# A change to a kernel

A Trainium2 kernel in Tile. Each change is traced through the code before it is run; then its result is given, and at the end why.

## The inputs

From the reference program:

~~~python
D_MODEL = 2048
BATCH = 1
SEQ = 256
DEPTH = 1
SSM_EXPAND = 2
D_INNER = SSM_EXPAND * D_MODEL
SSM_HEAD_DIM = 64
SSM_HEADS = D_INNER // SSM_HEAD_DIM
SSM_GROUPS = 8
SSM_HEADS_PER_GROUP = SSM_HEADS // SSM_GROUPS
SSM_STATE = 128
SSM_CONV = 4
SSM_CHUNK = 256
D_XBC = D_INNER + 2 * SSM_GROUPS * SSM_STATE
ATTN_HEAD_DIM = 128
ATTN_HEADS = D_MODEL // ATTN_HEAD_DIM
D_ATTN = ATTN_HEADS * ATTN_HEAD_DIM
MOBA_BLOCK = 256
MOBA_TOPK = 3
MOBA_QCHUNK = 32
REL_BUCKETS = 32
REL_MAX_DIST = 128
D_FF = 5632
FFN_CONV = 3
EPS = 1e-6
IN_SPLITS = (D_INNER, D_XBC, SSM_HEADS, D_ATTN, D_ATTN, D_ATTN, 2 * D_MODEL)
D_IN_PROJ = sum(IN_SPLITS)
kernel_name = "hybrid_ssd_moba_convffn"
_drawn_inputs = setup_inputs
def setup_inputs(seed: int = 0) -> dict:
    key = jax.random.key(seed)
    ks = jax.random.split(key, 24)
    f32 = jnp.float32
    def nrm(k, shape, scale):
        return jax.random.normal(k, shape, f32) * scale
    dt0 = jnp.exp(jax.random.uniform(ks[5], (DEPTH, SSM_HEADS), f32, math.log(1e-3), math.log(1e-1)))
    return {
        "x": nrm(ks[0], (BATCH, SEQ, D_MODEL), 1.0),
        "attn_norm_w": 1.0 + nrm(ks[1], (DEPTH, D_MODEL), 0.02),
        "w_in": nrm(ks[2], (DEPTH, D_MODEL, D_IN_PROJ), D_MODEL ** -0.5),
        "b_gate": nrm(ks[3], (DEPTH, 2 * D_MODEL), 0.02),
        "ssm_conv_w": nrm(ks[4], (DEPTH, SSM_CONV, D_XBC), SSM_CONV ** -0.5),
        "ssm_conv_b": nrm(ks[6], (DEPTH, D_XBC), 0.02),
        "ssm_dt_bias": dt0 + jnp.log(-jnp.expm1(-dt0)),
        "ssm_a_log": jnp.log(jax.random.uniform(ks[7], (DEPTH, SSM_HEADS), f32, 1.0, 16.0)),
        "ssm_d": 1.0 + nrm(ks[8], (DEPTH, SSM_HEADS), 0.1),
        "ssm_norm_w": 1.0 + nrm(ks[9], (DEPTH, D_INNER), 0.02),
        "q_norm_w": 1.0 + nrm(ks[10], (DEPTH, ATTN_HEAD_DIM), 0.02),
        "k_norm_w": 1.0 + nrm(ks[11], (DEPTH, ATTN_HEAD_DIM), 0.02),
        "rel_bias": nrm(ks[12], (REL_BUCKETS, ATTN_HEADS), 0.5),
        "w_ssm_out": nrm(ks[13], (DEPTH, D_INNER, D_MODEL), D_INNER ** -0.5),
        "w_attn_out": nrm(ks[14], (DEPTH, D_ATTN, D_MODEL), D_ATTN ** -0.5),
        "w_out": nrm(ks[15], (DEPTH, D_MODEL, D_MODEL), D_MODEL ** -0.5),
        "ffn_norm_w": 1.0 + nrm(ks[16], (DEPTH, D_MODEL), 0.02),
        "w_up": nrm(ks[17], (DEPTH, D_MODEL, 2 * D_FF), D_MODEL ** -0.5),
        "ffn_conv_w": nrm(ks[18], (DEPTH, FFN_CONV, 2 * D_FF), FFN_CONV ** -0.5),
        "ffn_conv_b": nrm(ks[19], (DEPTH, 2 * D_FF), 0.02),
        "w_down": nrm(ks[20], (DEPTH, D_FF, D_MODEL), D_FF ** -0.5),
    }
def setup_inputs(seed=0):
    import zlib
    import numpy as np
    out = dict(_drawn_inputs(seed))
    spreads = {}
    factors = {'attn_norm_w': 3.18,
     'b_gate': 8.0,
     'ssm_conv_b': 3.889,
     'ssm_norm_w': 5.463,
     'q_norm_w': 8.0,
     'k_norm_w': 8.0,
     'ffn_norm_w': 4.356,
     'ffn_conv_b': 4.303,
     'ssm_d': 42.442}
    for name, (base, spread) in spreads.items():
        noise = np.random.default_rng([zlib.crc32(name.encode()), seed]).standard_normal(out[name].shape)
        drawn = base * np.exp(spread * noise) if base else spread * noise
        out[name] = __import__('jax').numpy.asarray(drawn.astype(out[name].dtype))
    for name, factor in factors.items():
        out[name] = (out[name] * factor).astype(out[name].dtype)
    return out
~~~

## The kernel

This version passes the check below.

~~~python
import math
import numpy as np
import concourse.bass as bass
import concourse.tile as tile
from concourse import mybir
F32 = mybir.dt.float32
F32R = mybir.dt.float32r
AF = mybir.ActivationFunctionType
ALU = mybir.AluOpType
MUL, ADD, SUB, MAX, MIN = ALU.mult, ALU.add, ALU.subtract, ALU.max, ALU.min
DM, T, DI, G, NS, H, HD, DFF = 2048, 256, 4096, 8, 128, 16, 128, 5632
KT = DM // 128
DXBC = DI + 2 * G * NS
NFF = DFF // 128
EPS = 1e-6
LN_EXP = "natural_log_exp_and_others"
NEG = -1.0e30
REL_BUCKETS, REL_MAX_DIST = 32, 128
_SMALL = {}
def _small_layout():
    off = 0
    for name, n in (("attn_w", 16), ("ffn_w", 16), ("b_gate", 32), ("conv_w", 192), ("conv_b", 48),
                    ("ssm_norm", 32), ("ssm_d", 32), ("qn", 1), ("kn", 1), ("dt_bias", 1), ("a_log", 1),
                    ("fconv_w", 264), ("fconv_b", 88), ("ident", 128), ("tri", 128)):
        _SMALL[name] = (off, n)
        off += n
    return off
NSMALL = _small_layout()
def _onehot():
    u = np.arange(384)
    dist = 255 - u
    n = np.maximum(dist, 0)
    max_exact = REL_BUCKETS // 2
    nf = np.maximum(n, 1).astype(np.float32)
    large = max_exact + (np.log(nf / np.float32(max_exact)) / np.float32(math.log(REL_MAX_DIST / max_exact))
                         * np.float32(REL_BUCKETS - max_exact)).astype(np.int32)
    large = np.minimum(large, REL_BUCKETS - 1)
    b = np.where(n < max_exact, n, large)
    oh = np.zeros((REL_BUCKETS + 1, 384), np.float32)
    oh[b[:256], u[:256]] = 1.0
    oh[REL_BUCKETS, 256:] = 1.0
    return oh
def _cm(w, c0, n):
    k = w.shape[0] // 128
    v = w[:, c0:c0 + n * 128].reshape(k, 128, n, 128).transpose(2, 1, 0, 3)
    return np.ascontiguousarray(v).reshape(n, 128, k * 128)
def _tm(w, c0, n):
    v = w[:, c0:c0 + n * 256].reshape(2, 8, 128, n, 256).transpose(3, 0, 2, 1, 4)
    return np.ascontiguousarray(v).reshape(n * 2, 128, 2048)
def _col(v):
    return v.reshape(-1, 128).T
def host_layout(a):
    x = np.asarray(a["x"])[0]
    w_in = np.asarray(a["w_in"])[0]
    zo, xo = 0, DI
    dto = DI + DXBC
    qo = dto + 64
    ko, vo, go = qo + DM, qo + 2 * DM, qo + 3 * DM
    z, xs = _cm(w_in, zo, 32), _cm(w_in, xo, 32)
    bm, cm = _cm(w_in, xo + DI, 8), _cm(w_in, xo + DI + G * NS, 8)
    wssd = np.stack([np.concatenate([z[4 * g:4 * g + 4], xs[4 * g:4 * g + 4], bm[g:g + 1], cm[g:g + 1]])
                     for g in range(G)])
    wq, wk = _tm(w_in, qo, 8), _tm(w_in, ko, 8)
    wdt = np.ascontiguousarray(w_in[:, dto:dto + 64].reshape(16, 128, 64).transpose(1, 0, 2)).reshape(128, 1024)
    wso = np.asarray(a["w_ssm_out"])[0].reshape(4, 8, 128, 8, 2, 128).transpose(0, 3, 2, 4, 1, 5)
    wd = np.asarray(a["w_down"])[0]
    cw = np.asarray(a["ssm_conv_w"])[0].reshape(4, 48, 128).transpose(2, 1, 0).reshape(128, 192)
    fw = np.asarray(a["ffn_conv_w"])[0].reshape(3, 88, 128).transpose(2, 1, 0).reshape(128, 264)
    parts = {
        "attn_w": _col(np.asarray(a["attn_norm_w"])[0]), "ffn_w": _col(np.asarray(a["ffn_norm_w"])[0]),
        "b_gate": _col(np.asarray(a["b_gate"])[0]), "conv_w": cw, "conv_b": _col(np.asarray(a["ssm_conv_b"])[0]),
        "ssm_norm": _col(np.asarray(a["ssm_norm_w"])[0]),
        "ssm_d": _col(np.repeat(np.asarray(a["ssm_d"])[0], 64)),
        "qn": np.asarray(a["q_norm_w"])[0][:, None], "kn": np.asarray(a["k_norm_w"])[0][:, None],
        "dt_bias": np.tile(np.asarray(a["ssm_dt_bias"])[0], 2)[:, None],
        "a_log": np.tile(np.asarray(a["ssm_a_log"])[0], 2)[:, None],
        "fconv_w": fw, "fconv_b": _col(np.asarray(a["ffn_conv_b"])[0]),
        "ident": np.eye(128, dtype=np.float32), "tri": np.triu(np.ones((128, 128), np.float32)),
    }
    small = np.concatenate([parts[n] for n in _SMALL], axis=1)
    assert small.shape == (128, NSMALL)
    rel = np.concatenate([np.asarray(a["rel_bias"]), np.full((1, H), NEG, np.float32)], axis=0)
    return {
        "xT": np.ascontiguousarray(x.T.reshape(16, 128, T).transpose(1, 0, 2)),
        "small": np.ascontiguousarray(small),
        "rel": np.ascontiguousarray(rel), "onehot": _onehot(),
        "wv": _tm(w_in, vo, 8),
        "wqk": np.ascontiguousarray(np.stack([wq.reshape(8, 2, 128, 2048), wk.reshape(8, 2, 128, 2048)], axis=1)),
        "wga": _cm(w_in, go + DM, 16), "wgs": _cm(w_in, go, 16),
        "wao": _cm(np.asarray(a["w_attn_out"])[0], 0, 16),
        "wdt": wdt, "wssd": wssd,
        "wso": np.ascontiguousarray(wso).reshape(4, 8, 128, 2048),
        "wout": _cm(np.asarray(a["w_out"])[0], 0, 16),
        "wup": _cm(np.asarray(a["w_up"])[0], 0, 88),
        "wd0": _cm(wd[:2048], 0, 16), "wd1": _cm(wd[2048:4096], 0, 16), "wd2": _cm(wd[4096:], 0, 16),
    }
class Spread:
    def __init__(self):
        self.work = []
    def add(self, gen, units):
        self.work.append([list_steps(gen), units])
    def tick(self):
        for w in self.work:
            n = -(-len(w[0]) // max(w[1], 1))
            for f in w[0][:n]:
                for g in (f if isinstance(f, list) else [f]):
                    g()
            w[0] = w[0][n:]
            w[1] -= 1
        self.work = [w for w in self.work if w[0]]
    def flush(self):
        while self.work:
            for w in self.work:
                w[1] = 1
            self.tick()
def list_steps(steps):
    return list(steps)
def build(nc, d, out):
    with tile.TileContext(nc) as tc:
        _body(tc, nc, d, out)
def _body(tc, nc, d, out):
    V, S, PE = nc.vector, nc.scalar, nc.tensor
    import contextlib
    ctx = contextlib.ExitStack()
    base = ctx.enter_context(tc.tile_pool(name="base", bufs=1))
    dram = ctx.enter_context(tc.tile_pool(name="dram", bufs=1, space=bass.MemoryType.DRAM))
    psum = ctx.enter_context(tc.tile_pool(name="psum", bufs=4, space=bass.MemoryType.PSUM))
    def unit(src, n=2048, before=None):
        raw = base.tile([128, 2048], F32, name="wraw", bufs=3)
        if before is None:
            nc.sync.dma_start(raw[:, :n], src)
        parts = []
        for c in range(2):
            hi = base.tile([128, 1024], F32R, name="whi", bufs=3)
            lo = base.tile([128, 1024], F32R, name="wlo", bufs=3)
            m = n // 2 if before is None else n // 4
            for i in range(0, n // 2, m):
                s = slice(c * n // 2 + i, c * n // 2 + i + m)
                if before is not None:
                    nc.sync.dma_start(raw[:, s], src[:, s])
                    before(2 * c + i // m)
                S.activation(hi[:, i:i + m], raw[:, s], AF.Copy)
                V.tensor_tensor(lo[:, i:i + m], raw[:, s], hi[:, i:i + m].bitcast(F32), op=SUB)
            parts.append((hi, lo))
        return parts
    def mm_tile():
        return psum.tile([128, 512], F32, name="mm", bufs=4)
    def c_tile():
        return psum.tile([128, 512], F32, name="cc", bufs=4)
    def cm_chunk(ps, part, xh, xl, k0, nk, first, last):
        hi, lo = part
        for k in range(nk):
            w = hi[:, k * 128:(k + 1) * 128]
            PE.matmul(ps, w, xh[:, k0 + k], start=first and k == 0, stop=False)
            PE.matmul(ps, w, xl[:, k0 + k], start=False, stop=False)
        for k in range(nk):
            PE.matmul(ps, lo[:, k * 128:(k + 1) * 128], xh[:, k0 + k], start=False, stop=last and k == nk - 1)
    def cm_unit(src, xh, xl, nk=16):
        parts = unit(src, nk * 128)
        ps = mm_tile()[:, :T]
        for c in range(2):
            cm_chunk(ps, parts[c], xh, xl, c * nk // 2, nk // 2, c == 0, c == 1)
        return ps
    def mm3(ps, ah, al, bh, bl, first=True, last=True):
        PE.matmul(ps, ah, bh, start=first, stop=False)
        PE.matmul(ps, ah, bl, start=False, stop=False)
        PE.matmul(ps, al, bh, start=False, stop=last)
    small = base.tile([128, NSMALL], F32, name="small")
    aw = base.tile([128, KT], F32, name="aw")
    rx = base.tile([128, 2], F32, name="rx")
    rx2 = base.tile([128, 2, 2], F32, name="rx2")
    base.tile([128, 232], F32, name="pad0")
    nc.sync.dma_start(aw, d["small"][:, _SMALL["attn_w"][0]:_SMALL["attn_w"][0] + KT])
    xs_slot = lambda name: base.tile([128, 8192], F32, name=name, tag="s32", bufs=3)
    def r32(name):
        t = base.tile([128, 2, 16, T], F32R, name=name, tag="s32", bufs=3)
        return t, t[:, 0], t[:, 1]
    _, hph, hpl = r32("hp")
    xt_full = xs_slot("xt")
    xt = xt_full[:, :16 * T].rearrange("p (k t) -> p k t", t=T)
    sq = xt_full[:, 16 * T:].rearrange("p (k t) -> p k t", t=T)
    S.preload_act_table_set(LN_EXP)
    nc.sync.dma_start(xt[:, 0:2], d["xT"][:, 0:2])
    def sm(name, i=0, n=1, rows=slice(0, 128)):
        o, _ = _SMALL[name]
        return small[rows, o + i:o + i + n]
    ident = sm("ident", 0, 128)
    ones = base.tile([128, 128], F32, name="ones")
    nc.gpsimd.memset(ones, 1.0)
    onesr = base.tile([128, 128], F32R, name="onesr")
    nc.gpsimd.memset(onesr.bitcast(F32), 1.0)
    def all_sum(pool, v, out, name, **kw):
        t = pool.tile([128, 2, T], F32R, name=name, **kw)
        S.activation(t[:, 0], v, AF.Copy)
        V.tensor_tensor(t[:, 1], v, t[:, 0].bitcast(F32), op=SUB)
        ps = c_tile()
        PE.matmul(ps.rearrange("p (a t) -> p a t", t=T), onesr, t, start=True, stop=True)
        S.activation(out, ps[:, T:], AF.Copy)
        V.tensor_tensor(out, ps[:, :T], out, op=ADD)
    def hp_split(k):
        S.activation(hph[:, k], xt[:, k], AF.Copy, scale=aw[:, k:k + 1])
        V.scalar_tensor_tensor(hpl[:, k], xt[:, k], aw[:, k:k + 1], hph[:, k].bitcast(F32), op0=MUL, op1=SUB)
    def rsq(pool, v, shape, name, bufs=1):
        return rsq_in(v, pool.tile(shape, F32, name=name + "_l", bufs=bufs),
                      pool.tile(shape, F32, name=name + "_r", bufs=bufs))
    def rsq_in(v, l, r):
        S.activation(l, v, AF.Ln)
        S.activation(r, l, AF.Exp, scale=-0.5)
        V.tensor_tensor(l, r, r, op=MUL)
        V.scalar_tensor_tensor(l, l, -0.5, v, op0=MUL, op1=MUL)
        V.scalar_tensor_tensor(r, l, 1.5, r, op0=ADD, op1=MUL)
        return r
    rb = base.tile([128, T], F32, name="rb")
    base.tile([128, 16], F32, name="pad1")
    def x_squares():
        for c in range(4):
            S.activation(sq[:, 4 * c:4 * c + 4], xt[:, 4 * c:4 * c + 4], AF.Square)
        for c in range(1, 4):
            V.tensor_tensor(sq[:, 0:4], sq[:, 0:4], sq[:, 4 * c:4 * c + 4], op=ADD)
        V.tensor_tensor(sq[:, 0:2], sq[:, 0:2], sq[:, 2:4], op=ADD)
        V.tensor_tensor(sq[:, 0], sq[:, 0], sq[:, 1], op=ADD)
    def x_stats(pool):
        pc = c_tile()
        for tt in range(2):
            PE.matmul(pc[:, tt:tt + 1], sq[:, 0, tt * 128:(tt + 1) * 128], ones[:, 0:1], start=True, stop=True)
        vb = pool.tile([128, T], F32, name="xvb")
        all_sum(pool, sq[:, 0], vb, "xsp")
        v = pool.tile([128, 2], F32, name="xv")
        V.tensor_scalar(v, pc[:, 0:2], 1.0 / DM, EPS, op0=MUL, op1=ADD)
        V.tensor_copy(rx, rsq(pool, v, [128, 2], "xc"))
        V.tensor_tensor(v, rx, rx, op=MUL)
        for h in range(2):
            V.tensor_scalar(rx2[:, :, h], v, 1.0 / HD, None, op0=MUL)
        V.tensor_scalar(vb, vb, 1.0 / DM, EPS, op0=MUL, op1=ADD)
        V.tensor_copy(rb, rsq(pool, vb, [128, T], "xb"))
    attn = contextlib.ExitStack()
    ap = attn.enter_context(tc.tile_pool(name="attn", bufs=1))
    qscale = ap.tile([128, 1], F32, name="qscale")
    brow = dram.tile([H, 384], F32, name="brow")
    brep = dram.tile([H, 128, 384], F32, name="brep")
    def bias_rows():
        rel = ap.tile([REL_BUCKETS + 1, H], F32, name="rel")
        oh = ap.tile([REL_BUCKETS + 1, 384], F32, name="oh")
        nc.gpsimd.dma_start(rel, d["rel"])
        nc.gpsimd.dma_start(oh, d["onehot"])
        pb = c_tile()
        PE.matmul(pb[:H, :384], rel, oh, start=True, stop=True)
        rows = ap.tile([H, 384], F32, name="brows")
        V.tensor_copy(rows, pb[:H, :384])
        nc.gpsimd.dma_start(brow, rows)
        nc.gpsimd.dma_start(brep, bass.AP(tensor=brow.tensor, offset=brow.offset, ap=[[384, H], [0, 128], [1, 384]]))
        V.tensor_scalar(qscale, sm("qn"), HD ** -0.5, None, op0=MUL)
    vt, vh, vl = None, None, None
    def tm_chunk(pst, part, k0, first, last):
        hi, lo = part
        for k in range(4):
            wh = hi[:, k * 256:(k + 1) * 256]
            for tt in range(2):
                ts = slice(tt * 128, (tt + 1) * 128)
                PE.matmul(pst[tt], hph[:, k0 + k, ts], wh, start=first and k == 0, stop=False)
                PE.matmul(pst[tt], hpl[:, k0 + k, ts], wh, start=False, stop=False)
        for k in range(4):
            wl = lo[:, k * 256:(k + 1) * 256]
            for tt in range(2):
                ts = slice(tt * 128, (tt + 1) * 128)
                PE.matmul(pst[tt], hph[:, k0 + k, ts], wl, start=False, stop=last and k == 3)
    def tm_units(srcs, after_unit, before=None, mid=None):
        pst = None
        for u in range(2):
            parts = unit(srcs[u], before=before and (lambda c, u=u: before(u, c)))
            if pst is None:
                pst = [mm_tile()[:, :256] for _ in range(2)]
            for c in range(2):
                tm_chunk(pst, parts[c], u * 8 + c * 4, u == 0 and c == 0, u == 1 and c == 1)
                if mid and u == 1 and c == 0:
                    mid()
            after_unit(u)
        return pst
    vt = base.tile([128, 2, 2, DM], F32R, name="vt", tag="s32", bufs=3)
    vh, vl = vt[:, 0], vt[:, 1]
    def evac(cb, pst):
        cs = slice(cb * 256, (cb + 1) * 256)
        for tt in range(2):
            S.activation(vh[:, tt, cs], pst[tt], AF.Copy, scale=rx[:, tt:tt + 1])
            V.scalar_tensor_tensor(vl[:, tt, cs], pst[tt], rx[:, tt:tt + 1], vh[:, tt, cs].bitcast(F32),
                                   op0=MUL, op1=SUB)
    for cb in range(8):
        def before(u, c):
            k = 8 * u + 2 * c
            if k < 14:
                nc.sync.dma_start(xt[:, k + 2:k + 4], d["xT"][:, k + 2:k + 4])
            hp_split(k)
            hp_split(k + 1)
        def after(u, cb=cb):
            if cb == 1 and u == 0:
                x_squares()
            if cb == 2 and u == 0:
                nc.sync.dma_start(small, d["small"])
            if cb == 4 and u == 0:
                bias_rows()
        pst = tm_units([d["wv"][2 * cb], d["wv"][2 * cb + 1]], after, before if cb == 0 else None,
                       (lambda: x_stats(ap)) if cb == 1 else None)
        if cb == 0:
            evac0 = pst
            continue
        if cb == 1:
            evac(0, evac0)
        evac(cb, pst)
    _, oh_, ol_ = r32("ot")
    pts = []
    for i in range(2):
        pth = ap.tile([128, 512], F32R, name=f"pth{i}")
        ptl = ap.tile([128, 512], F32R, name=f"ptl{i}")
        nc.gpsimd.memset(pth[:, 0:128].bitcast(F32), 0.0)
        nc.gpsimd.memset(ptl[:, 0:128].bitcast(F32), 0.0)
        pts.append((pth, ptl))
    def qk_post(pst, name):
        ss = ap.tile([128, 2, 2], F32, name=name + "ss", bufs=2)
        junk = ap.tile([128, 128], F32, name="junk", bufs=1)
        for tt in range(2):
            for h in range(2):
                S.activation(junk, pst[tt][:, h * 128:(h + 1) * 128], AF.Square, accum_out=ss[:, tt, h:h + 1])
        V.tensor_tensor(ss, ss, rx2, op=MUL)
        V.tensor_scalar(ss, ss, EPS, None, op0=ADD)
        r = rsq(ap, ss, [128, 2, 2], name + "r", bufs=2)
        raw = ap.tile([128, 2, 2, 128], F32, name=name + "n", bufs=1)
        for tt in range(2):
            V.tensor_scalar(r[:, tt], r[:, tt], rx[:, tt:tt + 1], None, op0=MUL)
            for h in range(2):
                V.tensor_scalar(raw[:, tt, h], pst[tt][:, h * 128:(h + 1) * 128], r[:, tt, h:h + 1], None, op0=MUL)
        return raw
    def attn_steps(j, qn, kn):
        st = {}
        steps = []
        def load_bias():
            st["b"] = ap.tile([128, 2, 256], F32, name="bias", bufs=1)
            src = bass.AP(tensor=brep.tensor, offset=brep.offset + 2 * j * 128 * 384 + 127,
                          ap=[[383, 128], [128 * 384, 2], [1, 256]])
            nc.gpsimd.dma_start(st["b"], src)
        def tr(key, n, w):
            def f():
                ps = c_tile()
                for h in range(2):
                    for tt in range(2):
                        PE.transpose(ps[:, h * 256 + tt * 128:h * 256 + (tt + 1) * 128], n[:, tt, h], ident)
                hi = ap.tile([128, 512], F32R, name=key + "h", bufs=1)
                lo = ap.tile([128, 512], F32R, name=key + "l", bufs=1)
                S.activation(hi, ps, AF.Copy, scale=w)
                V.scalar_tensor_tensor(lo, ps, w, hi.bitcast(F32), op0=MUL, op1=SUB)
                st[key] = (hi, lo)
            return f
        def scores(h):
            def f():
                qh, ql = st["q"]
                kh, kl = st["k"]
                ps = c_tile()
                ks = slice(h * 256, (h + 1) * 256)
                for tt in range(2):
                    qs = slice(h * 256 + tt * 128, h * 256 + (tt + 1) * 128)
                    mm3(ps[:, tt * 256:(tt + 1) * 256], qh[:, qs], ql[:, qs], kh[:, ks], kl[:, ks])
                p = ap.tile([128, 384], F32, name="p", bufs=2)
                mx = ap.tile([128, 2], F32, name="mx", bufs=2)
                V.tensor_tensor_reduce(p[:, 0:128], ps[:, 0:128], st["b"][:, h, 128:256], 1.0, -3.0e38, ADD, MAX,
                                       mx[:, 0:1])
                V.tensor_tensor_reduce(p[:, 128:384], ps[:, 256:512], st["b"][:, h], 1.0, -3.0e38, ADD, MAX,
                                       mx[:, 1:2])
                V.tensor_scalar(mx, mx, -1.0, None, op0=MUL)
                st["p", h], st["mx", h] = p, mx
            return f
        def soft(h):
            def f():
                p, mx = st["p", h], st["mx", h]
                sums = ap.tile([128, 2], F32, name="sums", bufs=2)
                S.activation(p[:, 0:128], p[:, 0:128], AF.Exp, bias=mx[:, 0:1], accum_out=sums[:, 0:1])
                S.activation(p[:, 128:384], p[:, 128:384], AF.Exp, bias=mx[:, 1:2], accum_out=sums[:, 1:2])
                V.reciprocal(sums, sums)
                V.tensor_scalar(p[:, 0:128], p[:, 0:128], sums[:, 0:1], None, op0=MUL)
                V.tensor_scalar(p[:, 128:384], p[:, 128:384], sums[:, 1:2], None, op0=MUL)
            return f
        def ptr(h):
            def f():
                p = st["p", h]
                ps = c_tile()
                PE.transpose(ps[:, 128:256], p[:, 256:384], ident)
                PE.transpose(ps[:, 256:384], p[:, 0:128], ident)
                PE.transpose(ps[:, 384:512], p[:, 128:256], ident)
                pth, ptl = pts[h]
                S.activation(pth[:, 128:512], ps[:, 128:512], AF.Copy)
                V.tensor_tensor(ptl[:, 128:512], ps[:, 128:512], pth[:, 128:512].bitcast(F32), op=SUB)
            return f
        def pv(h):
            def f():
                if h == 0:
                    st["o"] = c_tile()
                pth, ptl = pts[h]
                hc = slice((2 * j + h) * 128, (2 * j + h + 1) * 128)
                po = st["o"][:, h * 256:(h + 1) * 256]
                for kt in range(2):
                    ps_ = slice(256, 512) if kt == 0 else slice(0, 256)
                    mm3(po, vh[:, kt, hc], vl[:, kt, hc], pth[:, ps_], ptl[:, ps_], kt == 0, kt == 1)
                if h == 1:
                    o = st["o"].rearrange("p (h t) -> p h t", t=T)
                    S.activation(oh_[:, 2 * j:2 * j + 2], o, AF.Copy)
                    V.tensor_tensor(ol_[:, 2 * j:2 * j + 2], o, oh_[:, 2 * j:2 * j + 2].bitcast(F32), op=SUB)
            return f
        return [[load_bias, tr("q", qn, qscale), tr("k", kn, sm("kn"))], [scores(0), scores(1), soft(0), soft(1)],
                [ptr(0), ptr(1)], [pv(0), pv(1)]]
    sp = Spread()
    for j in range(8):
        qp = tm_units([d["wqk"][j, 0, 0], d["wqk"][j, 0, 1]], lambda u: sp.tick())
        qn = qk_post(qp, "q")
        kp = tm_units([d["wqk"][j, 1, 0], d["wqk"][j, 1, 1]], lambda u: sp.tick())
        kn = qk_post(kp, "k")
        sp.flush()
        sp.add(attn_steps(j, qn, kn), 4)
    ma = [dram.tile([128, T], F32, name=f"ma{i}") for i in range(KT)]
    gs = [dram.tile([128, T], F32, name=f"gs{i}") for i in range(KT)]
    mid = contextlib.ExitStack()
    gpsA = []
    def gate_attn(o):
        pg = cm_unit(d["wga"][o], hph, hpl)
        g = gate_pool.tile([128, T], F32, name="g", bufs=5)
        V.tensor_tensor(g, pg, rb, op=MUL)
        S.activation(g, g, AF.Sigmoid, bias=sm("b_gate", 16 + o))
        return g
    gate_pool = base
    gl = {}
    for o in range(4):
        gl[o] = gate_attn(o)
        sp.tick()
    sp.flush()
    attn.close()
    hnt, hnh, hnl = r32("hn")
    xb = mid.enter_context(tc.tile_pool(name="xb", bufs=1))
    def hn_steps():
        steps = []
        for c in range(4):
            def f(c=c):
                xr = xb.tile([128, 4, T], F32, name="xr", bufs=2)
                S.dma_start(xr, d["xT"][:, 4 * c:4 * c + 4])
                for k in range(4):
                    V.scalar_tensor_tensor(xr[:, k], xr[:, k], sm("attn_w", 4 * c + k), rb, op0=MUL, op1=MUL)
                ks = slice(4 * c, 4 * c + 4)
                S.activation(hnh[:, ks], xr, AF.Copy)
                V.tensor_tensor(hnl[:, ks], xr, hnh[:, ks].bitcast(F32), op=SUB)
            steps.append(f)
        return steps
    sp.add(hn_steps(), 8)
    for o in range(KT):
        if o >= 4:
            gl[o] = gate_attn(o)
            sp.tick()
        po = cm_unit(d["wao"][o], oh_, ol_)
        g = gl.pop(o)
        V.tensor_tensor(g, g, po, op=MUL)
        nc.gpsimd.dma_start(ma[o], g)
        sp.tick()
    sp.flush()
    mid.close()
    ssd = contextlib.ExitStack()
    sd = ssd.enter_context(tc.tile_pool(name="ssd", bufs=1))
    slotA = xs_slot("slotA")
    yacc = slotA[:, :KT * T].rearrange("p (k t) -> p k t", t=T)
    pre = [slotA[:, KT * T:KT * T + 10 * T].rearrange("p (k t) -> p k t", t=T),
           sd.tile([128, 10, T], F32, name="pre1")]
    yt = base.tile([128, 2, 2, 8, T], F32R, name="yt", tag="s32", bufs=3)
    o = (KT + 10) * T
    comb = slotA[:, o:o + T]
    acol = slotA[:, o + T:o + 2 * T].rearrange("p (a b) -> p a b", b=128)
    yz = slotA[:, o + 2 * T:o + 6 * T].rearrange("p (k t) -> p k t", t=T)
    acs = dram.tile([64, T], F32, name="acs")
    na = sd.tile([128, 1], F32, name="na")
    def dt_unit():
        raw = base.tile([128, 2048], F32, name="wraw", bufs=3)
        nc.sync.dma_start(raw[:, :1024], d["wdt"])
        rv = raw[:, :1024].rearrange("p (k c) -> p k c", c=64)
        ps = mm_tile()[:, :T]
        for c in range(2):
            w = base.tile([128, 1024], F32R, name="whi", bufs=3).rearrange("p (k a c) -> p k a c", a=2, c=64)
            ks = slice(8 * c, 8 * c + 8)
            S.activation(w[:, :, 0], rv[:, ks], AF.Copy)
            V.tensor_tensor(w[:, :, 1], rv[:, ks], w[:, :, 0].bitcast(F32), op=SUB)
            for k in range(8):
                wk = w[:, k].rearrange("p a c -> p (a c)")
                PE.matmul(ps, wk, hnh[:, 8 * c + k], start=c == 0 and k == 0, stop=False)
                PE.matmul(ps, wk, hnl[:, 8 * c + k], start=False, stop=c == 1 and k == 7)
        return ps
    def dt_steps(ps):
        w = sd.tile([128, 3, T], F32, name="dtw", tag="m", bufs=2)[0:64]
        v, e, s = w[:, 0], w[:, 1], w[:, 2]
        q = sd.tile([128, T], F32, name="dtq", tag="xf", bufs=2)[0:64]
        V.tensor_scalar(v, ps[0:64], sm("dt_bias")[0:64], None, op0=ADD)
        V.tensor_tensor(v, ps[64:128], v, op=ADD)
        V.tensor_scalar(e, v, -1.0, None, op0=MUL)
        V.tensor_tensor(e, e, v, op=MIN)
        S.activation(e, e, AF.Exp)
        S.activation(na, sm("a_log"), AF.Exp)
        V.tensor_scalar(na, na, -1.0, None, op0=MUL)
        V.tensor_scalar(s, e, 2.0, None, op0=ADD)
        V.reciprocal(s, s)
        V.tensor_tensor(e, e, s, op=MUL)
        V.tensor_tensor(s, e, e, op=MUL)
        V.tensor_scalar(q, s, 1.0 / 17, None, op0=MUL)
        for k in range(7, 0, -1):
            V.scalar_tensor_tensor(q, q, 1.0 / (2 * k + 1), s, op0=ADD, op1=MUL)
        V.scalar_tensor_tensor(q, q, 1.0, e, op0=ADD, op1=MUL)
        V.tensor_scalar(q, q, 2.0, None, op0=MUL)
        V.scalar_tensor_tensor(v, v, 0.0, q, op0=MAX, op1=ADD)
        V.tensor_copy(comb[64:128], v)
        V.tensor_scalar(e, v, na[0:64], None, op0=MUL)
        V.memset(q, 1.0)
        V.tensor_tensor_scan(comb[0:64], q, e, 0.0, MUL, ADD)
        nc.gpsimd.dma_start(acs, comb[0:64])
    def dt_cols():
        pc = c_tile()
        for tt in range(2):
            PE.transpose(pc[:, tt * 128:(tt + 1) * 128], comb[:, tt * 128:(tt + 1) * 128], ident)
        V.tensor_copy(acol, pc[:, 0:256].rearrange("p (a b) -> p a b", b=128))
    def group_units(g):
        pr = pre[g % 2]
        for i in range(10):
            ps = cm_unit(d["wssd"][g, i], hnh, hnl)
            if i < 4:
                S.activation(pr[:, i], ps, AF.Copy)
            else:
                ti = 4 * g + i - 4 if i < 8 else (32 + g if i == 8 else 40 + g)
                acc = pr[:, i]
                S.activation(acc, ps, AF.Identity, scale=sm("conv_w", 4 * ti + 3), bias=sm("conv_b", ti))
                for k in (2, 1, 0):
                    sh = 3 - k
                    V.scalar_tensor_tensor(acc[:, sh:], ps[:, :T - sh], sm("conv_w", 4 * ti + k), acc[:, sh:],
                                           op0=MUL, op1=ADD)
            yield i
    def core_steps(g):
        pr = pre[g % 2]
        st = {}
        steps = []
        def silu():
            last = S.activation(pr, pr, AF.Silu)
            with tc.issue_after(last.ins):
                S.preload_act_table_set(LN_EXP)
            bh = sd.tile([128, 2, T], F32R, name="bch")
            bl = sd.tile([128, 2, T], F32R, name="bcl")
            S.activation(bh, pr[:, 8:10], AF.Copy)
            V.tensor_tensor(bl, pr[:, 8:10], bh.bitcast(F32), op=SUB)
            st["b"] = (bh, bl)
        def bc():
            bh, bl = st["b"]
            ps = c_tile()
            for s in range(2):
                ss = slice(s * 128, (s + 1) * 128)
                mm3(ps[:, s * 256:(s + 1) * 256], bh[:, 0, ss], bl[:, 0, ss], bh[:, 1], bl[:, 1])
            cb = sd.tile([128, 384], F32, name="cb")
            V.tensor_tensor(cb[:, 0:128], ps[:, 0:128], sm("tri", 0, 128), op=MUL)
            V.tensor_copy(cb[:, 128:256], ps[:, 128:256])
            V.tensor_tensor(cb[:, 256:384], ps[:, 384:512], sm("tri", 0, 128), op=MUL)
            st["cb"] = cb
            st["xh"] = sd.tile([128, 2, 512], F32R, name="xh")
            st["xl"] = sd.tile([128, 2, 512], F32R, name="xl")
        def xtr(s):
            def f():
                ps = c_tile()
                for i in range(4):
                    PE.transpose(ps[:, i * 128:(i + 1) * 128], pr[:, 4 + i, s * 128:(s + 1) * 128], ident)
                xf = sd.tile([128, 8, 64], F32, name="xf", bufs=2)
                dtc = acol[:, s, 64 + 8 * g:72 + 8 * g]
                V.tensor_tensor(xf, ps.rearrange("p (h c) -> p h c", c=64),
                                dtc[:, :, None].to_broadcast([128, 8, 64]), op=MUL)
                xff = xf.rearrange("p h c -> p (h c)")
                S.activation(st["xh"][:, s], xff, AF.Copy)
                V.tensor_tensor(st["xl"][:, s], xff, st["xh"][:, s].bitcast(F32), op=SUB)
            return f
        def load_a(p):
            ab = sd.tile([128, 2, T], F32, name="ab", bufs=2)
            h0 = 8 * g + 2 * p
            nc.gpsimd.dma_start(ab, bass.AP(tensor=acs.tensor, offset=acs.offset + h0 * T,
                                            ap=[[0, 128], [T, 2], [1, T]]))
            st["ab", p] = ab
        def dec(p):
            def f():
                if p == 0:
                    load_a(0)
                if p < 3:
                    load_a(p + 1)
                ab = st.pop(("ab", p))
                h0 = 8 * g + 2 * p
                m = sd.tile([128, 768], F32, name="m", bufs=2)
                for h in range(2):
                    V.tensor_scalar(m[:, h * 256:(h + 1) * 256], ab[:, h], acol[:, 0, h0 + h:h0 + h + 1], 0.0,
                                    op0=SUB, op1=MIN)
                    V.tensor_scalar(m[:, 512 + h * 128:640 + h * 128], ab[:, h, 128:256],
                                    acol[:, 1, h0 + h:h0 + h + 1], 0.0, op0=SUB, op1=MIN)
                S.activation(m, m, AF.Exp)
                m0 = m[:, 0:512].rearrange("p (h t) -> p h t", t=256)
                m1 = m[:, 512:768].rearrange("p (h t) -> p h t", t=128)
                V.tensor_tensor(m0, m0, st["cb"][:, None, 0:256].to_broadcast([128, 2, 256]), op=MUL)
                V.tensor_tensor(m1, m1, st["cb"][:, None, 256:384].to_broadcast([128, 2, 128]), op=MUL)
                mh = sd.tile([128, 768], F32R, name="mh", bufs=2)
                ml = sd.tile([128, 768], F32R, name="ml", bufs=2)
                S.activation(mh, m, AF.Copy)
                V.tensor_tensor(ml, m, mh.bitcast(F32), op=SUB)
                st["m", p] = (mh, ml)
            return f
        def ydot(p):
            def f():
                mh, ml = st.pop(("m", p))
                xh, xl = st["xh"], st["xl"]
                cs = slice(p * 128, (p + 1) * 128)
                ps = c_tile()
                mm3(ps, xh[:, 0, cs], xl[:, 0, cs], mh[:, 0:512], ml[:, 0:512], True, False)
                po = ps.rearrange("p (h t) -> p h t", t=256)[:, :, 128:256]
                m1 = lambda a: a[:, 512:768].rearrange("p (h t) -> p h t", t=128)
                mm3(po, xh[:, 1, cs], xl[:, 1, cs], m1(mh), m1(ml), False, True)
                for h in range(2):
                    rs = slice(h * 64, (h + 1) * 64)
                    V.scalar_tensor_tensor(yz[rs, p], pr[rs, 4 + p], sm("ssm_d", 4 * g + p, 1, rs),
                                           ps[rs, h * 256:(h + 1) * 256], op0=MUL, op1=ADD)
                V.tensor_tensor(yz[:, p], yz[:, p], pr[:, p], op=MUL)
            return f
        def norm1():
            sqt, sq2 = [sd.tile([128, 2, T], F32, name=f"sqt{i}", tag="xf", bufs=2) for i in range(2)]
            S.activation(sqt, yz[:, 0:2], AF.Square)
            S.activation(sq2, yz[:, 2:4], AF.Square)
            V.tensor_tensor(sqt, sqt, sq2, op=ADD)
            V.tensor_tensor(sqt[:, 0], sqt[:, 0], sqt[:, 1], op=ADD)
            st["sq"] = sqt
        def norm1b():
            w = sd.tile([128, 3, T], F32, name="nw", tag="m", bufs=2)
            all_sum(sd, st["sq"][:, 0], w[:, 0], "nsp", tag="cb")
            V.tensor_scalar(w[:, 0], w[:, 0], 1.0 / 512, EPS, op0=MUL, op1=ADD)
            st["r"] = rsq_in(w[:, 0], w[:, 1], w[:, 2])
        def norm2():
            r = st["r"]
            for i in range(4):
                V.scalar_tensor_tensor(yz[:, i], yz[:, i], sm("ssm_norm", 4 * g + i), r, op0=MUL, op1=MUL)
            o = 4 * (g % 2)
            b = (g // 2) % 2
            yh = yt[:, b, 0, o:o + 4]
            S.activation(yh, yz, AF.Copy)
            V.tensor_tensor(yt[:, b, 1, o:o + 4], yz, yh.bitcast(F32), op=SUB)
        steps = [silu, [bc, xtr(0), xtr(1)], dec(0), dec(1), ydot(0), dec(2), ydot(1), dec(3), ydot(2), ydot(3),
                 norm1, norm1b, norm2]
        return steps
    def out_unit(q, u, done):
        parts = unit(d["wso"][q, u])
        yh, yl = yt[:, q % 2, 0], yt[:, q % 2, 1]
        for c in range(2):
            o = 2 * u + c
            ps = mm_tile()[:, :T]
            cm_chunk(ps, parts[c], yh, yl, 0, 8, True, True)
            done(o, ps)
    def acc_done(q):
        def f(o, ps):
            if q == 0:
                S.activation(yacc[:, o], ps, AF.Copy)
            else:
                V.tensor_tensor(yacc[:, o], ps, yacc[:, o], op=ADD)
        return f
    def gate_ssm(o):
        pg = cm_unit(d["wgs"][o], hnh, hnl)
        g = gate_pool.tile([128, T], F32, name="g", bufs=5)
        S.activation(g, pg, AF.Sigmoid, bias=sm("b_gate", o))
        nc.gpsimd.dma_start(gs[o], g)
    dt_steps(dt_unit())
    go = 0
    for step in range(9):
        if step < 8:
            for i in group_units(step):
                if step == 0 and i == 3:
                    dt_cols()
                sp.tick()
        outs = [(((step - 3) // 2), ((step - 3) % 2) * 4 + u) for u in range(4)] if step >= 3 else []
        ng = {1: 4, 2: 4, 8: 8}.get(step, 0)
        for _ in range(ng):
            gate_ssm(go)
            go += 1
            sp.tick()
        for q, u in outs:
            out_unit(q, u, acc_done(q))
            sp.tick()
        sp.flush()
        if step < 8:
            nu = 14
            if step == 7:
                nu = 10
            sp.add(core_steps(step), nu)
    _, mh_, ml_ = r32("mt")
    def merge(o, ps):
        g = gate_pool.tile([128, T], F32, name="g", bufs=5)
        a = gate_pool.tile([128, T], F32, name="g", bufs=5)
        nc.gpsimd.dma_start(g, gs[o])
        nc.gpsimd.dma_start(a, ma[o])
        V.tensor_tensor(yacc[:, o], ps, yacc[:, o], op=ADD)
        V.tensor_tensor(yacc[:, o], yacc[:, o], g, op=MUL)
        V.tensor_tensor(a, yacc[:, o], a, op=ADD)
        S.activation(mh_[:, o], a, AF.Copy)
        V.tensor_tensor(ml_[:, o], a, mh_[:, o].bitcast(F32), op=SUB)
    for u in range(8):
        out_unit(3, u, merge)
    ssd.close()
    fctx = contextlib.ExitStack()
    fp = fctx.enter_context(tc.tile_pool(name="ffn", bufs=1))
    x1f = xs_slot("x1")
    x1 = x1f[:, :KT * T].rearrange("p (k t) -> p k t", t=T)
    for c in range(4):
        S.dma_start(x1[:, 4 * c:4 * c + 4], d["xT"][:, 4 * c:4 * c + 4])
    _, fh, fl = r32("fh")
    ssum = fp.tile([128, T], F32, name="ssum")
    for o in range(KT):
        ps = cm_unit(d["wout"][o], mh_, ml_)
        V.tensor_tensor(x1[:, o], ps, x1[:, o], op=ADD)
        S.activation(fh[:, o], x1[:, o], AF.Copy, scale=sm("ffn_w", o))
        V.scalar_tensor_tensor(fl[:, o], x1[:, o], sm("ffn_w", o), fh[:, o].bitcast(F32), op0=MUL, op1=SUB)
        if o == 0:
            S.activation(ssum, x1[:, o], AF.Square)
        else:
            t = fp.tile([128, T], F32, name="sqx", bufs=2)
            S.activation(t, x1[:, o], AF.Square)
            V.tensor_tensor(ssum, ssum, t, op=ADD)
    all_sum(fp, ssum, ssum, "ssp")
    V.tensor_scalar(ssum, ssum, 1.0 / DM, EPS, op0=MUL, op1=ADD)
    fr = rsq(fp, ssum, [128, T], "fr")
    thirds = [(0, 16), (16, 16), (32, 12)]
    wd = ["wd0", "wd1", "wd2"]
    acts = []
    def up(th):
        f0, n = thirds[th]
        if th == 1:
            at = fp.tile([128, 2, 16, T], F32R, name="a2")
        else:
            at = base.tile([128, 2, 16, T], F32R, name=f"a{th}", tag="s32", bufs=3)
        for i in range(n):
            cv = []
            for half in range(2):
                ti = half * NFF + f0 + i
                ps = cm_unit(d["wup"][ti], fh, fl)
                u = fp.tile([128, T], F32, name="u", bufs=2)
                V.tensor_tensor(u, ps, fr, op=MUL)
                c = fp.tile([128, T], F32, name=f"c{half}", bufs=2)
                S.activation(c, u, AF.Identity, scale=sm("fconv_w", 3 * ti + 2), bias=sm("fconv_b", ti))
                for k in (1, 0):
                    sh = 2 - k
                    V.scalar_tensor_tensor(c[:, sh:], u[:, :T - sh], sm("fconv_w", 3 * ti + k), c[:, sh:],
                                           op0=MUL, op1=ADD)
                cv.append(c)
            S.activation(cv[0], cv[0], AF.Silu)
            V.tensor_tensor(cv[0], cv[0], cv[1], op=MUL)
            S.activation(at[:, 0, i], cv[0], AF.Copy)
            V.tensor_tensor(at[:, 1, i], cv[0], at[:, 0, i].bitcast(F32), op=SUB)
        acts.append(at)
    def down(th):
        at = acts[th]
        n = thirds[th][1]
        for o in range(KT):
            ps = cm_unit(d[wd[th]][o], at[:, 0], at[:, 1], n)
            V.tensor_tensor(x1[:, o], ps, x1[:, o], op=ADD)
            if th == 2:
                S.dma_start(out[o], x1[:, o])
    up(0)
    up(1)
    down(0)
    up(2)
    down(1)
    down(2)
    fctx.close()
    ctx.close()
OUT_SHAPE = (KT, 128, T)
def make(arrays):
    import concourse.bacc as bacc
    nc = bacc.Bacc("TRN2", target_bir_lowering=False, num_devices=1)
    d = {n: nc.dram_tensor(n, a.shape, F32, kind="ExternalInput").ap() for n, a in arrays.items()}
    out = nc.dram_tensor("out", OUT_SHAPE, F32, kind="ExternalOutput").ap()
    build(nc, d, out)
    return nc
def kernel(**inputs):
    from concourse.bass_utils import run_bass_kernel_spmd as run
    arrays = host_layout(inputs)
    nc = make(arrays)
    r = run(nc, [arrays], core_ids=[0])
    o = r.results[0]["out"]
    return np.ascontiguousarray(o.reshape(DM, T).T)[None]
~~~

## The check

Each version is built for the chip and then run in the instruction-level simulator with its race detector on. The run must end, and the outputs must be finite and agree with the reference within bounds. A version can fail by a data race, a semaphore race, a deadlock, NaN or inf, wrong values, a read of memory that it has not written, or a refusal by the build. The simulator fills memory that was never written with NaN and refuses most reads of bytes that still belong to an earlier tile. Tile gives a tile its slot at its first write; tiles of one tag take their slots in the order in which the code first writes them, while other ready work may be reordered; a deadlock over slots is found when the kernel is built.

## Change 1, to the kernel above

~~~diff
--- before.py
+++ after.py
@@ -45,8 +45,8 @@
     v = w[:, c0:c0 + n * 128].reshape(k, 128, n, 128).transpose(2, 1, 0, 3)
     return np.ascontiguousarray(v).reshape(n, 128, k * 128)
 def _tm(w, c0, n):
-    v = w[:, c0:c0 + n * 256].reshape(2, 8, 128, n, 256).transpose(3, 0, 2, 1, 4)
-    return np.ascontiguousarray(v).reshape(n * 2, 128, 2048)
+    v = w[:, c0:c0 + n * 512].reshape(4, 4, 128, n, 512).transpose(3, 0, 2, 1, 4)
+    return np.ascontiguousarray(v).reshape(n, 4, 128, 2048)
 def _col(v):
     return v.reshape(-1, 128).T
 def host_layout(a):
@@ -60,7 +60,7 @@
     bm, cm = _cm(w_in, xo + DI, 8), _cm(w_in, xo + DI + G * NS, 8)
     wssd = np.stack([np.concatenate([z[4 * g:4 * g + 4], xs[4 * g:4 * g + 4], bm[g:g + 1], cm[g:g + 1]])
                      for g in range(G)])
-    wq, wk = _tm(w_in, qo, 8), _tm(w_in, ko, 8)
+    wq, wk = _tm(w_in, qo, 4), _tm(w_in, ko, 4)
     wdt = np.ascontiguousarray(w_in[:, dto:dto + 64].reshape(16, 128, 64).transpose(1, 0, 2)).reshape(128, 1024)
     wso = np.asarray(a["w_ssm_out"])[0].reshape(4, 8, 128, 8, 2, 128).transpose(0, 3, 2, 4, 1, 5)
     wd = np.asarray(a["w_down"])[0]
@@ -84,8 +84,8 @@
         "xT": np.ascontiguousarray(x.T.reshape(16, 128, T).transpose(1, 0, 2)),
         "small": np.ascontiguousarray(small),
         "rel": np.ascontiguousarray(rel), "onehot": _onehot(),
-        "wv": _tm(w_in, vo, 8),
-        "wqk": np.ascontiguousarray(np.stack([wq.reshape(8, 2, 128, 2048), wk.reshape(8, 2, 128, 2048)], axis=1)),
+        "wv": _tm(w_in, vo, 4),
+        "wqk": np.ascontiguousarray(np.stack([wq, wk], axis=1)),
         "wga": _cm(w_in, go + DM, 16), "wgs": _cm(w_in, go, 16),
         "wao": _cm(np.asarray(a["w_attn_out"])[0], 0, 16),
         "wdt": wdt, "wssd": wssd,
@@ -168,7 +168,7 @@
     small = base.tile([128, NSMALL], F32, name="small")
     aw = base.tile([128, KT], F32, name="aw")
     rx = base.tile([128, 2], F32, name="rx")
-    rx2 = base.tile([128, 2, 2], F32, name="rx2")
+    rx2 = base.tile([128, 2, 4], F32, name="rx2")
     base.tile([128, 232], F32, name="pad0")
     nc.sync.dma_start(aw, d["small"][:, _SMALL["attn_w"][0]:_SMALL["attn_w"][0] + KT])
     xs_slot = lambda name: base.tile([128, 8192], F32, name=name, tag="s32", bufs=3)
@@ -229,7 +229,7 @@
         V.tensor_scalar(v, pc[:, 0:2], 1.0 / DM, EPS, op0=MUL, op1=ADD)
         V.tensor_copy(rx, rsq(pool, v, [128, 2], "xc"))
         V.tensor_tensor(v, rx, rx, op=MUL)
-        for h in range(2):
+        for h in range(4):
             V.tensor_scalar(rx2[:, :, h], v, 1.0 / HD, None, op0=MUL)
         V.tensor_scalar(vb, vb, 1.0 / DM, EPS, op0=MUL, op1=ADD)
         V.tensor_copy(rb, rsq(pool, vb, [128, T], "xb"))
@@ -253,53 +253,50 @@
     vt, vh, vl = None, None, None
     def tm_chunk(pst, part, k0, first, last):
         hi, lo = part
-        for k in range(4):
-            wh = hi[:, k * 256:(k + 1) * 256]
+        for k in range(2):
+            wh = hi[:, k * 512:(k + 1) * 512]
             for tt in range(2):
                 ts = slice(tt * 128, (tt + 1) * 128)
                 PE.matmul(pst[tt], hph[:, k0 + k, ts], wh, start=first and k == 0, stop=False)
                 PE.matmul(pst[tt], hpl[:, k0 + k, ts], wh, start=False, stop=False)
-        for k in range(4):
-            wl = lo[:, k * 256:(k + 1) * 256]
+        for k in range(2):
+            wl = lo[:, k * 512:(k + 1) * 512]
             for tt in range(2):
                 ts = slice(tt * 128, (tt + 1) * 128)
-                PE.matmul(pst[tt], hph[:, k0 + k, ts], wl, start=False, stop=last and k == 3)
+                PE.matmul(pst[tt], hph[:, k0 + k, ts], wl, start=False, stop=last and k == 1)
     def tm_units(srcs, after_unit, before=None, mid=None):
         pst = None
-        for u in range(2):
-            parts = unit(srcs[u], before=before and (lambda c, u=u: before(u, c)))
+        for u in range(4):
+            parts = unit(srcs[u], before=before and (lambda c, u=u: before(4 * u + c)))
             if pst is None:
-                pst = [mm_tile()[:, :256] for _ in range(2)]
+                pst = [mm_tile() for _ in range(2)]
             for c in range(2):
-                tm_chunk(pst, parts[c], u * 8 + c * 4, u == 0 and c == 0, u == 1 and c == 1)
-                if mid and u == 1 and c == 0:
+                tm_chunk(pst, parts[c], u * 4 + c * 2, u == 0 and c == 0, u == 3 and c == 1)
+                if mid and u == 2 and c == 0:
                     mid()
             after_unit(u)
         return pst
     vt = base.tile([128, 2, 2, DM], F32R, name="vt", tag="s32", bufs=3)
     vh, vl = vt[:, 0], vt[:, 1]
     def evac(cb, pst):
-        cs = slice(cb * 256, (cb + 1) * 256)
+        cs = slice(cb * 512, (cb + 1) * 512)
         for tt in range(2):
             S.activation(vh[:, tt, cs], pst[tt], AF.Copy, scale=rx[:, tt:tt + 1])
             V.scalar_tensor_tensor(vl[:, tt, cs], pst[tt], rx[:, tt:tt + 1], vh[:, tt, cs].bitcast(F32),
                                    op0=MUL, op1=SUB)
-    for cb in range(8):
-        def before(u, c):
-            k = 8 * u + 2 * c
-            if k < 14:
+    for cb in range(3):
+        def before(k):
+            if k % 2 == 0 and k < 14:
                 nc.sync.dma_start(xt[:, k + 2:k + 4], d["xT"][:, k + 2:k + 4])
             hp_split(k)
-            hp_split(k + 1)
         def after(u, cb=cb):
             if cb == 1 and u == 0:
                 x_squares()
+            if cb == 1 and u == 2:
+                nc.sync.dma_start(small, d["small"])
             if cb == 2 and u == 0:
-                nc.sync.dma_start(small, d["small"])
-            if cb == 4 and u == 0:
                 bias_rows()
-        pst = tm_units([d["wv"][2 * cb], d["wv"][2 * cb + 1]], after, before if cb == 0 else None,
-                       (lambda: x_stats(ap)) if cb == 1 else None)
+        pst = tm_units(d["wv"][cb], after, before if cb == 0 else None, (lambda: x_stats(ap)) if cb == 1 else None)
         if cb == 0:
             evac0 = pst
             continue
@@ -315,18 +312,18 @@
         nc.gpsimd.memset(ptl[:, 0:128].bitcast(F32), 0.0)
         pts.append((pth, ptl))
     def qk_post(pst, name):
-        ss = ap.tile([128, 2, 2], F32, name=name + "ss", bufs=2)
+        ss = ap.tile([128, 2, 4], F32, name=name + "ss", bufs=2)
         junk = ap.tile([128, 128], F32, name="junk", bufs=1)
         for tt in range(2):
-            for h in range(2):
+            for h in range(4):
                 S.activation(junk, pst[tt][:, h * 128:(h + 1) * 128], AF.Square, accum_out=ss[:, tt, h:h + 1])
         V.tensor_tensor(ss, ss, rx2, op=MUL)
         V.tensor_scalar(ss, ss, EPS, None, op0=ADD)
-        r = rsq(ap, ss, [128, 2, 2], name + "r", bufs=2)
-        raw = ap.tile([128, 2, 2, 128], F32, name=name + "n", bufs=1)
+        r = rsq(ap, ss, [128, 2, 4], name + "r", bufs=2)
+        raw = ap.tile([128, 2, 4, 128], F32, name=name + "n", bufs=1)
         for tt in range(2):
             V.tensor_scalar(r[:, tt], r[:, tt], rx[:, tt:tt + 1], None, op0=MUL)
-            for h in range(2):
+            for h in range(4):
                 V.tensor_scalar(raw[:, tt, h], pst[tt][:, h * 128:(h + 1) * 128], r[:, tt, h:h + 1], None, op0=MUL)
         return raw
     def attn_steps(j, qn, kn):
@@ -342,7 +339,7 @@
                 ps = c_tile()
                 for h in range(2):
                     for tt in range(2):
-                        PE.transpose(ps[:, h * 256 + tt * 128:h * 256 + (tt + 1) * 128], n[:, tt, h], ident)
+                        PE.transpose(ps[:, h * 256 + tt * 128:h * 256 + (tt + 1) * 128], n[:, tt, 2 * (j % 2) + h], ident)
                 hi = ap.tile([128, 512], F32R, name=key + "h", bufs=1)
                 lo = ap.tile([128, 512], F32R, name=key + "l", bufs=1)
                 S.activation(hi, ps, AF.Copy, scale=w)
@@ -406,13 +403,15 @@
         return [[load_bias, tr("q", qn, qscale), tr("k", kn, sm("kn"))], [scores(0), scores(1), soft(0), soft(1)],
                 [ptr(0), ptr(1)], [pv(0), pv(1)]]
     sp = Spread()
-    for j in range(8):
-        qp = tm_units([d["wqk"][j, 0, 0], d["wqk"][j, 0, 1]], lambda u: sp.tick())
+    tick = lambda u: sp.tick()
+    for b in range(4):
+        qp = tm_units(d["wqk"][b, 0], tick)
         qn = qk_post(qp, "q")
-        kp = tm_units([d["wqk"][j, 1, 0], d["wqk"][j, 1, 1]], lambda u: sp.tick())
+        kp = tm_units(d["wqk"][b, 1], tick)
         kn = qk_post(kp, "k")
         sp.flush()
-        sp.add(attn_steps(j, qn, kn), 4)
+        sp.add(attn_steps(2 * b, qn, kn) + attn_steps(2 * b + 1, qn, kn), 8)
+    evac(3, tm_units(d["wv"][3], tick))
     ma = [dram.tile([128, T], F32, name=f"ma{i}") for i in range(KT)]
     gs = [dram.tile([128, T], F32, name=f"gs{i}") for i in range(KT)]
     mid = contextlib.ExitStack()
~~~

### Trace

1. The diff in order.
- `_tm`: row blocks become (4,4,128) and column blocks 512 wide; the result is `(n, 4, 128, 2048)`.
- `wq, wk, wv` use n = 4; `wqk` becomes a plain stack of shape (4,2,4,128,2048).
- `rx2` grows to `[128, 2, 4]`, filled for four h.
- `tm_chunk` uses two k-tiles of 512 columns; `tm_units` uses four units and full-bank `mm` tiles, with `mid` at u == 2.
- `evac` covers 512 columns of `vt`.
- The V loop runs cb 0..2; `before` takes one k; the `small` load and `bias_rows` move to cb 1 u 2 and cb 2 u 0.
- `qk_post` handles four heads; `qn`/`kn` are `[128,2,4,128]` with `bufs=1`.
- `tr` selects head `2 * (j % 2) + h`.
- The q/k loop has four blocks, each adding two j's steps over 8 units; `evac(3, tm_units(d["wv"][3], tick))` follows it.

2. Weight layout. Row = u*512 + k*128 + p, packed column = k*512 + c. `unit` splits at 1024, so chunk c holds k = 2c and 2c+1. `tm_chunk` gets k0 = `u * 4 + c * 2`: (0,0) gives tiles 0,1; (2,1) gives 10,11; (3,1) gives 14,15. All sixteen appear once. `d["wqk"][b, 0]` is [4,128,2048] and `srcs[u]` is [128,2048]. The layout agrees.

3. First-pass x loads. With `before` set, m = 512 and the callback index is 0..3, so k = 4u+c covers 0..15. k=0 loads xt 2:4, k=6 loads 8:10, k=12 loads 14:16; k=14 loads nothing. `hp_split(1)` reads from the initial `xt[:, 0:2]` and `hp_split(15)` from the load at k=12. Each chunk's hp tiles are written before its matmuls.

4. PSUM. `pst` tiles are [128,512] fp32, 2048 bytes, exactly a bank, and N = 512 is the most one matmul may write (the Trainium skill's PSUM page). The chain starts at u=0, c=0, k=0 only, and stops at u=3, c=1, k=1. Two banks are held by cb 0 and two by cb 1 until `evac(0)`, `evac(1)`; `mm` has 4. cb 2 then takes the released pair. x_stats uses `cc` tiles, a separate four banks. Nothing overlaps.

5. Statistics and `small`. `x_squares()` runs after cb 1 u 0, when xt is complete; `mid` follows at u 2, c 0. rx is written before `evac(0)`. x_stats reads ones, onesr and sq, none from `small`. The load of `small` is issued after cb 1 u 2, and `bias_rows`, which reads `sm("qn")`, runs at cb 2 u 0. The reader follows the writer.

6. Four-head statistics. `ss` [128,2,4] times `rx2` [128,2,4] matches; h = 0..3 fills all eight columns by `accum_out`. `raw[:, tt, h]` is written for all h, and the last slice of `pst[tt]` ends at 512. For j=5, `tr` reads heads 2 and 3 of block 2, global heads 10 and 11, as required.

7. Space. Base is about 159,680 bytes: s32 98,304, wraw 24,576, whi and wlo 24,576, g 5,120, small and others the rest. The attn pool is about 39,100 after the 4,096-byte growth of qn and kn. The sum is near 198,800 against roughly 212,992. `rx2` goes from 16 to 32 bytes, within the padding, so the tighter ssd phase (about 51,232 bytes in its pool) stays as it was. It fits.

8. Slot reuse of `qn`, `bufs=1`. In block b=1, four ticks run during the q units: all of j=0. Then `qk_post(qp, "q")` writes a new `qn`, yet `tr("q")` for j=1 reads the old one at tick 5, during the k units. Is this a cycle? The new first write waits for the old tile's transposes. Those need old qn, a `cc` bank and the `qh`/`ql` slots, whose prior readers are j=0's scores; none needs the new qn. kp uses the other two `mm` banks while qp keeps its pair. The transposes are therefore ready work that may be placed ahead of the waiting write, leaving no circular dependence. A residual risk remains if the scheduler does not look past it.

9. `kn` in the same block: `qk_post(kp, "k")` comes after tick 8, and j=1 reads the old kn at tick 5. No inversion.

10. Who writes `vt` before `pv` reads it? `evac(0)`, `evac(1)`, `evac(2)` write columns 0..1535, heads 0..11. Blocks b=0..2 add j=0..5, which read `hc = slice((2 * j + h) * 128, ...)`, up to head 11, column 1535. The flush at the end of b=3 completes j=4,5. These readers are covered.

11. The last block adds j=6 and j=7 with 8 steps and 8 units, so `n = -(-len(w[0]) // max(w[1], 1))` is 1 on each tick. Then comes `evac(3, tm_units(d["wv"][3], tick))`. Python evaluates the argument first, and `tm_units` calls `after_unit(u)` for u = 0..3.
- u=0: load_bias, tr q, tr k of j=6.
- u=1: scores and soft.
- u=2: ptr(0), ptr(1).
- u=3: `[pv(0), pv(1)]` of j=6.

12. Does the fourth step really touch the missing columns? For j=6, h=0: hc = 1536..1663; h=1: 1664..1791. `mm3(po, vh[:, kt, hc], vl[:, kt, hc], ...)` reads both. Their only writer is `evac(3)` with cs = 1536..2047, which is traced after `tm_units` returns. Dependencies follow traced order, so the write waits for those reads as a write after a read; no schedule can put it first.

13. Could the bytes hold something else? `vt` takes the third s32 slot; hp and xt hold the other two, and no earlier tile used this one. Columns 1536..1791 were never written. j=7's pv comes at tick 8, in the gate loop after `evac(3)`, and would be sound.

14. Forecast. Layout, banks, statistics and space hold; the qn slot inversion is only a possible build-time concern. The certain fault is j=6's `pv` on the fourth tick reading heads 12 and 13 of vh and vl before their evacuation. The run is expected to fail on the read of unwritten bytes; the NaN filling them would otherwise spread into `oh_`.

Verdict before the run: it reads memory that it has not written, or goes out of bounds (chance of passing: 4 in 100).

### Result

The version read memory that it had not written, or went out of bounds.

~~~text
RuntimeError: Attempt to read data for sbuf tensor vt_85 (id: 16) accessed memory that's uninitialized
~~~

## Trying a fix

Step 11 found it: `vt_85` is the `vt` whose columns 1536 on, for j=6's `pv`, await `evac(3)`. The repair must move that `pv` past four ticks; promoting j=7's first step keeps the overlap and also removes step 8's `qn` inversion in blocks 1 to 3.

~~~diff
--- before.py
+++ after.py
@@ -411,5 +411,6 @@
         kn = qk_post(kp, "k")
         sp.flush()
-        sp.add(attn_steps(2 * b, qn, kn) + attn_steps(2 * b + 1, qn, kn), 8)
+        s0, s1 = attn_steps(2 * b, qn, kn), attn_steps(2 * b + 1, qn, kn)
+        sp.add(s0[:3] + s1[:1] + s0[3:] + s1[1:], 8)
     evac(3, tm_units(d["wv"][3], tick))
     ma = [dram.tile([128, T], F32, name=f"ma{i}") for i in range(KT)]
~~~

During the last V units the ticks now run three steps of j=6 and the transposes of j=7; `pv` of j=6 follows in the gate loop, after `evac(3)`. The promoted step reuses `bias`, `qh` and `kh` only after j=6's scores, and `pts` is rewritten only after j=6's `pv`. No tile grows. The remaining risk is a later fault that the early stop concealed, such as a slot or value error in the gate phase. Chance of passing: 91 in 100.

The patched version passed the check.

The run confirms the order of `evac(3)` before j=6's `pv` and shows no second fault; the patched version was not run on a chip. The patch cures the fault: it reorders steps, so that `pv` of j=6 reads after `evac(3)` has written, and keeps the V units beside attention work. It gives up one thing: `pv` of j=6 moves to the gate loop. The gain for `qn` was not tested alone. The word "must" above is too strict: tracing the last V units and `evac(3)` before the last `sp.add` would also put the write ahead of the read, and that order was not tried.

## Why change 1 failed

The rule comes from the code's order: Python evaluates an argument before the call that takes it, so whatever `tick` traces inside `tm_units` is traced before `evac`, and Tile orders conflicting accesses as traced. Before the change the whole V loop, `for cb in range(8)`, ended ahead of any `pv`. On a chip (not run) the matmuls would take whatever SBUF held and give wrong attention output, so this is real harm.

The trace in hindsight. The forecast was right, by the right cause. Steps 11 and 12 decided it.

Step 10 is false in "The flush at the end of b=3 completes j=4,5": the eight steps run on the eight ticks of that block's q and k units, so the flush finds nothing left. Its conclusion stands.

Step 8 left the `qn` inversion open; a read error raised in the simulator shows that the build found no cycle there. The patched version lacks that inversion: its `s1[:1]` runs on the fourth tick, before `qk_post(qp, "q")` writes the new `qn`.

To carry over. When a producer is moved late and its helper call runs interleaved consumer steps through a callback, count the ticks inside that call and check which columns those steps read before the call's own result is written.
